# A change to a kernel

A Trainium2 kernel in raw Bass. Each change is traced through the code before it is run; then its result is given, and at the end why.

## The inputs

From the reference program:

~~~python
D_MODEL = 1024
BATCH = 1
SEQ = 256
DEPTH = 2
F32 = jnp.float32
EPS = 1e-6
MEM_LEN = 256
MAX_POS_OFFSET = 1024
SSM_WIDTH = 512
SSM_GROUP = 16
SSM_GROUPS = SSM_WIDTH // SSM_GROUP
SSM_STATE = 64
DT_MIN = 1e-3
DT_MAX = 1e-1
ATT_HEAD_DIM = 64
ATT_SLOTS = 4
DIL_PAIRS = ((128, 1), (512, 4), (2048, 16))
N_DIL = len(DIL_PAIRS)
ATT_HEADS = ATT_SLOTS * N_DIL
ATT_WIDTH = ATT_HEADS * ATT_HEAD_DIM
ATT_OUT = ATT_SLOTS * ATT_HEAD_DIM
BLOCK = 128
ROPE_THETA = 10000.0
X_HEADS = 4
X_HEAD_DIM = 128
X_WIDTH = X_HEADS * X_HEAD_DIM
N_BRANCH = 3
IN_COLS = SSM_WIDTH + 3 * ATT_WIDTH + X_WIDTH + N_BRANCH * D_MODEL
D_FF = 2816
N_EXPERTS = 8
TOP_K = 2
D_FF_EXPERT = 3584
N_DENSE = (DEPTH + 1) // 2
N_MOE = DEPTH // 2
kernel_name = 'hybrid_s5_dilated_memory_moe_block'
~~~

The reference program's inputs, by name, type and shape:

~~~text
x: float32 [1, 256, 1024]
mem: float32 [1, 256, 1024]
positions: int32 [1, 256]
norm_mix: float32 [2, 1024]
w_in: float32 [2, 1024, 6400]
ssm_a_re: float32 [2, 32, 64]
ssm_a_im: float32 [2, 32, 64]
ssm_log_dt: float32 [2, 32]
ssm_b_re: float32 [2, 32, 64, 16]
ssm_b_im: float32 [2, 32, 64, 16]
ssm_c_re: float32 [2, 32, 16, 64]
ssm_c_im: float32 [2, 32, 16, 64]
ssm_d: float32 [2, 512]
ssm_w_glu: float32 [2, 512, 1024]
w_ssm_out: float32 [2, 512, 1024]
att_q_norm: float32 [2, 64]
att_k_norm: float32 [2, 64]
w_att_out: float32 [2, 256, 1024]
norm_mem: float32 [2, 1024]
w_mem_kv: float32 [2, 1024, 1024]
mem_q_norm: float32 [2, 128]
mem_k_norm: float32 [2, 128]
w_mem_out: float32 [2, 512, 1024]
w_o: float32 [2, 1024, 1024]
norm_ffn: float32 [2, 1024]
ffn_w_gate: float32 [1, 1024, 2816]
ffn_w_up: float32 [1, 1024, 2816]
ffn_w_down: float32 [1, 2816, 1024]
moe_w_router: float32 [1, 1024, 8]
moe_w_gate: float32 [1, 8, 1024, 3584]
moe_w_up: float32 [1, 8, 1024, 3584]
moe_w_down: float32 [1, 8, 3584, 1024]
~~~

## The kernel

This version passes the check below. Parts that the changes do not touch are left out, as marked.

~~~python
import math
from contextlib import ExitStack
import numpy as np
import concourse.bass as bass
from concourse import mybir
F32 = mybir.dt.float32
F32R = mybir.dt.float32r
I32 = mybir.dt.int32
ALU = mybir.AluOpType
ACT = mybir.ActivationFunctionType
AX = mybir.AxisListType
P = 128
BANK = 512
NEG = -1e30
EPS = 1e-6
# ... lines 16 to 21 left out
def decoder_trunk(nc, x_in, mem_in, positions, norm_mix, w_in, a_re, a_im, log_dt, b_re, b_im,
# ... lines 23 to 25 left out
    _, SEQ, D = x_in.shape
    MEM = mem_in.shape[1]
    L = norm_mix.shape[0]
    C = SEQ // P
# ... lines 30 to 33 left out
    SSM = GROUPS * GCH
    KS = SSM // P
    NJ = GROUPS * STATE // P
    HALF = SEQ // 2
    NV = NJ // 4
    HD = g_q.shape[1]
    SLOTS = w_att_out.shape[1] // HD
    DIL = (1, 4, 16)
    SPAN = 128
    NG = len(DIL)
    HEADS = NG * SLOTS
    AW = HEADS * HD
    XD = g_mq.shape[1]
    XW = w_mem_kv.shape[2] // 2
    XH = XW // XD
    Q0, K0, V0, MQ0, GATE0 = SSM, SSM + AW, SSM + 2 * AW, SSM + 3 * AW, SSM + 3 * AW + XW
# ... lines 50 to 68 left out
    def sem(name):
        if name not in sems:
            sems[name] = ctx.enter_context(nc.semaphore(name))
        return sems[name]
    def buffers(stack):
        return lambda name, shape, dt=F32: stack.enter_context(nc.sbuf_tensor(name, shape, dt))
    with ctx:
        sb = buffers(ctx)
        ps = ctx.enter_context(nc.psum_tensor("ps", [P, 8, BANK], F32))
# ... lines 78 to 98 left out
        before = sb("before", [P, P])
        ramp_i = sb("ramp_i", [P, SEQ], I32)
        ramp = sb("ramp", [P, SEQ])
        NPAR = 3 * L * KD + L * KS + 2 * L
# ... lines 103 to 106 left out
        gmq = par[:, NPAR - 2 * L:NPAR].rearrange("p (g l) -> p l g", g=2)
        ss = sb("ss", [P, 4])
        rs = sb("rs", [P, 4])
        half_neg = sb("half_neg", [P, 64])
# ... lines 111 to 126 left out
        gT = mb("gT", [P, KS, SEQ])
# ... lines 128 to 130 left out
        gT_hi = renamed("gT_hi", [P, KS, SEQ], F32R)
# ... lines 132 to 139 left out
        rqk = mb("rqk", [P, C, 2 * HEADS])
        rqk2 = mb("rqk2", [P, C, 2 * HEADS])
# ... lines 142 to 173 left out
        qkT = lb("qkT", [P, 2, HEADS // 2, SEQ])
# ... lines 175 to 178 left out
        qmT = lb("qmT", [P, XH, SEQ])
        kmT = lb("kmT", [P, XH, MEM])
# ... lines 181 to 214 left out
        def flat(t):
            names = "abcd"[:len(t.shape) - 1]
            return t[:].rearrange(f"p {' '.join(names)} -> p ({' '.join(names)})")
# ... lines 218 to 229 left out
        TABLE_PIECES = ((0, 4), (4, NJ))
# ... lines 231 to 293 left out
        USES, MIDDLE = tile_uses()
        SSM_COLS = 6
        def mixer_use(l, i):
            name, count = USES[i]
            return sem(name), count + l * {"columns_done": COL_TILES}.get(name, MIDDLE)
        ATT_UNITS = C * SLOTS
# ... lines 300 to 346 left out
        def _(sp):
            def load(n, src, shift=0, blocks_=None, cols_=slice(None)):
                if n >= R:
# ... lines 350 to 352 left out
                    else:
                        name, count = USES[i]
                        sp.wait_ge(sem(name), count + (0 if n < BASE[1] + R else {"columns_done": COL_TILES}.get(name, MIDDLE)))
# ... lines 356 to 443 left out
        def _(pool):
            built = sem("pool_chain")
            n = [0]
            def chain(ins):
                n[0] += 1
                ins.then_inc(built, 1)
                pool.wait_ge(built, n[0])
# ... lines 451 to 504 left out
            nc.gpsimd.memset(half_neg[:], -0.5)
# ... lines 506 to 513 left out
            for i in range(HD // 2):
                nc.gpsimd.memset(invf[:, i:i + 1], float(np.float32(10000.0) ** np.float32(-i / (HD // 2))))
# ... lines 516 to 531 left out
            for l in range(L):
                for qk, g in enumerate((g_q, g_k)):
                    pool.dma_start(gqk[:, l, qk, :], g[l:l + 1, :].to_broadcast([P, HD])).then_inc(params, 16)
            def rsqrt_mean(dst, src, count, of, done, eps=EPS):
                pool.wait_ge(*of)
                chain(nc.gpsimd.tensor_scalar(src, src, 1.0 / count, eps, ALU.mult, ALU.add))
                nc.gpsimd.tensor_tensor(dst, src, half_neg[:, 0:src.shape[1]], ALU.pow).then_inc(done, 1)
            rsqrt_mean(rs[:, 0:C], ss[:, 0:C], D, (sem("mem_squared"), 1), sem("mem_rs"))
            for l in range(L):
# ... lines 541 to 543 left out
                if l == 0:
                    pool.wait_ge(sem("phase_ready"), 2)
                    second_output(0)
                for v in range(NV):
                    if l == 0 and v == 1:
                        pool.wait_ge(sem("rope_ready"), 1)
                        pool.wait_ge(params, 16 * 2 * L)
                        rotary_gains(0)
# ... lines 552 to 558 stand in the diff
                    w = wv[v % 2]
                    pool.wait_ge(sem("states_turned"), NV * l + v + 1)
                    nc.gpsimd.tensor_tensor(w[:, :, 0, :], wc[:, :, 0, :], wp[:, :, 1, :], ALU.subtract)
                    nc.gpsimd.tensor_tensor(w[:, :, 1, :], wc[:, :, 1, :], wp[:, :, 0, :], ALU.add).then_inc(
                        sem("states_ready"), 1)
                rsqrt_mean(flat(scale_mq), rm[:, 0].rearrange("p c h -> p (c h)"), 1, (sem("mq_squared"), l + 1),
                           sem("mq_rs"), XD * EPS)
# ... lines 566 to 573 left out
        def _(pe):
# ... lines 575 to 592 left out
            acc = [0]
# ... lines 594 to 602 left out
            def part(n, i, tiles, lhs, k_tile, width=BANK, between=None):
                pair = 2 * (acc[0] % 2)
                if acc[0] >= 2 and i == 0:
                    pe.wait_ge(sem("columns_used"), acc[0] - 1)
# ... lines 607 to 623 left out
            def out_half_part(n, i, half, between=None):
                if i == 0:
                    pe.wait_ge(sem("columns_used"), acc[0] + half - 1)
# ... lines 627 to 639 left out
            def mixer(l):
# ... lines 641 to 679 left out
                def scan_inputs():
                    pe.wait_ge(sem("columns_used"), acc[0])
# ... lines 682 to 684 left out
                def in_half(k, between=None):
                    t, i = in_halves[k]
                    part(n_in + 2 * t, i, 2, inputs_split, KT, between=between)
                def step_of(t, shape):
                    return t.rearrange(shape, m=2)
                def direct_matrix():
                    pe.wait_ge(sem("mT_zero"), l + 1)
                    if l > 0:
                        pe.wait_ge(sem("bu_used"), NV * l + 1)
# ... lines 694 to 699 left out
                def rotated_input(v):
                    if v == l:
                        pe.wait_ge(sem("mT_ready"), l + 1)
                    if v > 0:
                        pe.wait_ge(sem("bu_used"), NV * l + v)
                    if v >= 2:
                        pe.wait_ge(sem("y_used"), KS * l + v - 1)
                    for r in range(2):
                        col = SEQ + r * HALF
                        for late in range(2):
                            for s, j in enumerate(visit_groups(v)):
# ... lines 711 to 720 left out
                def direct_output(v):
                    if v < NV - 1:
                        pe.wait_ge(sem("bu_used"), NV * l + v + 2)
# ... lines 724 to 726 left out
                def state_output(v):
# ... lines 728 to 730 left out
                    pe.wait_ge(sem("states_ready"), NV * l + v + 1)
                    for m, by in enumerate((cT, cT2)):
                        for r in range(2):
                            for s, j in enumerate(visit_groups(v)):
# ... lines 735 to 737 left out
                    last.then_inc(sem("y_done"), 1)
                in_half(0, scan_inputs)
                pe.wait_ge(sem("transposed_used"), tr[0])
                if l == 0:
                    direct_matrix()
                    in_half(1)
                    rotated_input(0)
                else:
                    rotated_input(0)
                    in_half(1)
                    direct_matrix()
                for k in range(2, 2 * SSM_COLS):
                    in_half(k)
                    if k in INPUT_AFTER[l]:
                        rotated_input(INPUT_AFTER[l].index(k) + 1)
                    if k in OUTPUT_AFTER[l]:
                        state_output(OUTPUT_AFTER[l].index(k))
# ... lines 755 to 767 stand in the diff
                        c, hd = (u - ATT_UNITS) // 2, (u - ATT_UNITS) % 2 * 2
                        for i in range(2):
                            last = nc.tensor.matmul(ps[:, 4, i * MEM:(i + 1) * MEM], qmT[:, hd + i, c * P:(c + 1) * P],
                                                    kmT[:, hd + i, :], start=True, stop=True)
                        return last
                    c, s = u // SLOTS, u % SLOTS
                    nk = (c + 1) * P
                    for g in range(NG):
                        hd = g * SLOTS + s
                        o = HD * (hd % 2)
                        bank, col = 4 + g * nk // BANK, g * nk % BANK
                        last = nc.tensor.matmul(ps[:, bank, col:col + nk], qkT[o:o + HD, 0, hd // 2, c * P:(c + 1) * P],
                                                qkT[o:o + HD, 1, hd // 2, 0:nk], start=True, stop=True)
# ... lines 781 to 787 left out
                def weigh_values(u):
                    nb = blocks_of(u)
                    for b in range(nb):
                        if u >= ATT_UNITS:
                            hd, kc = (u - ATT_UNITS) % 2 * 2 + b // 2, b % 2
                            o, v = 2 * P + b // 2 * XD, kv[:, kc, XW + hd * XD:XW + (hd + 1) * XD]
                            first, end = kc == 0, kc == 1
                        else:
                            c, s = u // SLOTS, u % SLOTS
                            g, kc = b // (c + 1), b % (c + 1)
                            o, vo = 2 * P, V0 + (g * SLOTS + s) * HD
                            v = z[:, kc, vo:vo + HD]
# ... lines 800 to 803 left out
                def narrow_rows(c, weights=None):
                    pair, width = 2 * (acc[0] % 2), COLS - IN_FULL * BANK
                    if weights is None:
                        pe.wait_ge(sem("columns_used"), acc[0] - 1)
                        weights = split_weights(n_in + LAST_IN + 2, width, 1)
                    w_hi, w_lo = weights
                    for k in range(KD):
                        if c == 0 and k == KD // 2:
                            split_half(2)
                        t = slice(c * P, (c + 1) * P)
# ... lines 814 to 819 left out
                for s in range(UNITS + 2):
# ... lines 821 to 833 left out
                    if s < len(FILL):
# ... lines 835 to 839 left out
                        elif t == "transposes":
                            pe.wait_ge(sem("glu_done"), l + 1)
                            pe.wait_ge(sem("columns_used"), acc[0] - 1)
# ... lines 843 to 866 left out
                for half in range(2):
                    pair = 2 * (acc[0] % 2)
                    pe.wait_ge(sem("columns_used"), acc[0] - 1)
# ... lines 870 to 879 left out
                part(n + 4, 0, 1, omT, KS, between=lambda: block_pairs(merged, 0, KT, (sem("merged_ready"), 2 * l + 1)))
# ... lines 881 to 1125 left out
        def _(act):
            emptied = [0]
            cols = [0]
            def from_batch(moves):
                act.wait_ge(sem("transposed"), emptied[0] + 1)
                for dst, src, scale in moves(ps[:, 4 + emptied[0] % 4, :]):
                    last = nc.scalar.activation(dst, src, ACT.Copy, scale=scale)
                emptied[0] += 1
                last.then_inc(sem("transposed_used"), 1)
            def pairs(dst, q, gain=None):
                def moves(b):
                    if gain is None:
                        return [(dst[:, q:q + 2, :], b.rearrange("p (k t) -> p k t", k=2), 1.0)]
                    return [(dst[:, q + i, :], b[:, i * SEQ:(i + 1) * SEQ], gain(q + i)) for i in range(2)]
                return moves
            split_tiles = [0]
            def weights_high(l, count=1):
                for _ in range(count):
                    m = split_tiles[0]
                    split_tiles[0] += 1
                    i = m - l * MIX_TILES
                    n = BASE[l] + i
                    act.wait_ge(full[n % R], 16 * (n // R + 1))
                    if i >= 2:
                        act.wait_ge(*mixer_use(l, i - 2))
                    for o in TILE_HALVES:
                        nc.scalar.activation(hi_m[:, m % 2, o], ring[:, n % R, o], ACT.Copy).then_inc(
                            sem("mixer_hi_ready"), 1)
            def take_columns(dst):
                act.wait_ge(sem("columns_done"), cols[0] + 1)
                pair = 2 * (cols[0] % 2)
                for c in range(C):
                    last = nc.scalar.activation(dst[:, c, :], ps[:, pair + c, 0:dst.shape[2]], ACT.Copy,
                                                scale=rs[:, 2 + c:3 + c])
                cols[0] += 1
                last.then_inc(sem("columns_used"), 1)
            def sum_squares(slot, src, done, junk=h):
# ... lines 1163 to 1165 left out
                last.then_inc(sem(done), 1)
            def state_steps(l):
# ... lines 1168 to 1170 left out
                nc.scalar.activation(s[:, 5, :], s[:, 9, :], ACT.Sin, scale=-1.0, bias=half_pi[0:NJ, :])
                nc.scalar.activation(s[:, 8, :], s[:, 4, :], ACT.Sin).then_inc(sem("step_ready"), 1)
            def coefficients_moves(b):
                n = len(COEFFICIENTS)
                return [(spT[:, 0:n, :], b[:, 0:n * NJ].rearrange("p (i j) -> p i j", i=n), 1.0)]
            def input_matrix_moves(dst, r, b):
                return [(dst[:, :, r, :], b.rearrange("p (q s) -> p q s", q=4), 1.0)]
            def output_matrix_moves(r, b):
# ... lines 1179 to 1186 stand in the diff
                                         bias=half_pi[:]).then_inc(sem("rotation_ready"), 1)
            def mixer(l):
                if l > 0:
                    act.wait_ge(sem("x_ready"), l)
                if l == 0:
                    act.wait_ge(sem("par_transposed"), 1)
                    nc.scalar.activation(par[:], ps[:, 0, 0:NPAR], ACT.Copy).then_inc(sem("par_ready"), 1)
                    act.wait_ge(sem("par_ready"), 1)
                    for q in range(0, KD, 2):
                        if q == KD // 2:
                            weights_high(0)
                        act.wait_ge(sem("transposed"), emptied[0] + 1)
                        b = ps[:, 4 + emptied[0] % 4, :]
                        for i in range(2):
                            last = nc.scalar.activation(xT_hi[:, q + i, :], b[:, i * SEQ:(i + 1) * SEQ], ACT.Copy,
                                                        scale=gains[:, 1, 0, q + i:q + i + 1])
                        last.then_inc(sem("memT_hi_ready"), 1)
                        emptied[0] += 1
                    weights_high(0)
                    for q in range(0, KD, 2):
                        act.wait_ge(sem("memT_low"), q // 2 + 1)
                        nc.scalar.activation(memT[:, q:q + 2, :], ps[:, 4 + q // 2 % 4, :].rearrange(
                            "p (k t) -> p k t", k=2), ACT.Copy).then_inc(sem("transposed_used"), 1)
                    act.wait_ge(lrates[l], 16 * 3)
                    nc.scalar.activation(dt16[:], dt16[:], ACT.Exp).then_inc(sem("dt_ready"), 1)
                    weights_high(l)
                else:
                    sum_squares(2, x, "x_squared", z)
                    weights_high(l)
                def input_transposed():
                    for q in range(0, KD, 2):
                        act.wait_ge(sem("transposed"), emptied[0] + 1)
                        b = ps[:, 4 + emptied[0] % 4, :]
                        for i in range(2):
                            last = nc.scalar.activation(in_hi[:, q + i, :], b[:, i * SEQ:(i + 1) * SEQ], ACT.Copy,
                                                        scale=gains[:, 0, l, q + i:q + i + 1])
                        last.then_inc(sem("input_hi_ready"), 1)
                        emptied[0] += 1
                def take_memory(half):
                    act.wait_ge(sem("mem_rs"), 1)
                    act.wait_ge(sem("columns_done"), cols[0] + 1)
                    for c in range(C):
                        last = nc.scalar.activation(kv[:, c, half * BANK:(half + 1) * BANK],
                                                    ps[:, 2 * (cols[0] % 2) + c, :], ACT.Copy, scale=rs[:, c:c + 1])
# ... lines 1231 to 1237 left out
                else:
# ... lines 1239 to 1241 left out
                    weights_high(l)
# ... lines 1243 to 1246 left out
                    from_batch(coefficients_moves)
                    weights_high(l)
                    act.wait_ge(sem("x_loaded"), 16)
                    sum_squares(2, x, "x_squared", z)
                weights_high(l)
                take_memory(1)
                if l > 0:
                    tables(l)
                weights_high(l)
                if l == 0:
                    for dst in (bT, bT2):
                        for r in range(2):
                            from_batch(lambda b: input_matrix_moves(dst, r, b))
                act.wait_ge(sem("x_rs"), 2 * l + 1)
                take_columns(z[:, :, 0:BANK])
                if l == 0:
                    act.wait_ge(sem("zeros_ready"), 1)
                    for r in range(2):
                        from_batch(lambda b: output_matrix_moves(r, b))
                for q in range(0, KS, 2):
                    from_batch(pairs(uT, q))
                weights_high(l)
                if l == 0:
                    weights_high(l)
                def take_direct():
                    act.wait_ge(sem("direct_done"), l + 1)
                    for g in range(4):
                        rows = slice(32 * g, 32 * g + 32)
                        last = nc.scalar.activation(mT[rows, :, rows], ps[rows, 6, 0:P].rearrange("p (q c) -> p q c", q=4),
                                                    ACT.Copy)
                    last.then_inc(sem("mT_ready"), 1)
                if l == 0:
                    take_direct()
                if l == 0:
                    act.wait_ge(sem("rope_angle_ready"), 1)
                    nc.scalar.activation(rope[:, 1], ang[:], ACT.Sin)
                    nc.scalar.activation(rope[:, 0], turns[:], ACT.Sin, scale=-1.0,
                                         bias=half_pi[:]).then_inc(sem("rope_ready"), 1)
                    act.wait_ge(sem("transposed_used"), batches_to(0, "c"))
                    for dst, i in ((cT2, 6), (c2_tmps[0], 7)):
# ... lines 1287 to 1294 stand in the diff
                            last = nc.scalar.activation(scrap(c, hd), src[:, c, o + hd * dim:o + (hd + 1) * dim],
                                                        ACT.Square, accum_out=sums(c, hd))
                    return last
# ... lines 1298 to 1306 stand in the diff
                    if k == 2 and l > 0:
                        take_direct()
                    if k in (2, 4, 6):
                        act.wait_ge(sem("columns_used"), cols[0])
                    if k == 3:
                        head_squares(kv, 0, XD, XH, lambda c, hd: rm[:, 1, c, hd:hd + 1],
                                     lambda c, hd: xT_hi[:, XH + hd, c * XD:(c + 1) * XD]).then_inc(sem("mk_squared"), 1)
                    if k in (4, 5):
                        qk_squares(0, k - 4)
                    if k in (6, 7):
                        last = qk_squares(1, k - 6)
                        if k == 7:
                            last.then_inc(sem("qk_squared"), 1)
                    if k == 9:
                        act.wait_ge(sem("mk_rs"), l + 1)
                        for c in range(C):
                            for hd in range(XH):
# ... lines 1324 to 1343 stand in the diff
                weights_high(l)
                for s in range(UNITS + 2):
                    if 1 <= s <= UNITS:
                        w = (4 if s > ATT_UNITS else NG * ((s - 1) // SLOTS + 1)) * P
                        act.wait_ge(sem("slot_done"), (UNITS + 2) * l + s + 1)
                        nc.scalar.activation(pT[:, 0:w], flat_banks(6, 2)[:, 0:w], ACT.Copy).then_inc(
                            sem("probsT_ready"), 1)
                    if s < ATT_UNITS:
                        w = NG * (s // SLOTS + 1) * P
                        act.wait_ge(sem("max_ready"), UNITS * l + s + 1)
                        nc.scalar.activation(pr[:, s % 2, 0:w], sc[:, s % 2, 0:w], ACT.Exp, scale=-1.0,
                                             bias=stat[:, s, 0:1], accum_out=stat[:, s, 1:2]).then_inc(
                                                 sem("probs_ready"), 1)
                    elif s < UNITS:
                        c, hd = (s - ATT_UNITS) // 2, (s - ATT_UNITS) % 2 * 2
                        act.wait_ge(sem("max_ready"), UNITS * l + s + 1)
                        for i in range(2):
                            last = nc.scalar.activation(
                                pr[:, s % 2, i * MEM:(i + 1) * MEM], ps[:, 4, i * MEM:(i + 1) * MEM], ACT.Exp,
                                scale=scale_mq[:, c, hd + i:hd + i + 1], bias=rm[:, 0, c, hd + i:hd + i + 1],
                                accum_out=rm[:, 1, c, hd + i:hd + i + 1])
                        last.then_inc(sem("probs_ready"), 1)
                    if s < AHEAD - 1:
                        weights_high(l)
                    if s < len(FILL):
# ... lines 1369 to 1377 left out
                        elif t == "transposes":
                            act.wait_ge(sem("columns_done"), cols[0] + 1)
                            pair = 2 * (cols[0] % 2)
                            nc.scalar.activation(flat(soT_hi), flat_banks(pair, 2), ACT.Copy).then_inc(
                                sem("soT_hi_ready"), 1)
                            cols[0] += 1
                        elif t == IN_FULL:
                            act.wait_ge(sem("columns_used"), cols[0])
                            take_columns(z[:, :, IN_FULL * BANK:COLS])
                        elif t != "out" and i == 1:
# ... lines 1388 to 1390 left out
                def branch_gate(b, done):
                    o = slice(GATE0 + b * D, GATE0 + (b + 1) * D)
                    nc.scalar.activation(z[:, :, o], z[:, :, o], ACT.Sigmoid).then_inc(sem(done), 1)
# ... lines 1394 to 1396 left out
                def operand_high(dst, q):
                    act.wait_ge(sem("transposed"), emptied[0] + 1)
                    b = ps[:, 4 + emptied[0] % 4, :]
                    nc.scalar.activation(dst[:, q:q + 2, :], b.rearrange("p (k t) -> p k t", k=2),
                                         ACT.Copy).then_inc(sem("xT_hi_ready"), 1)
# ... lines 1402 to 1419 left out
            def hi_part(src, src_full, m, shift, after=True, up=None):
# ... lines 1421 to 1425 left out
                nc.scalar.activation(hi[:, m % H, :], src, ACT.Copy).then_inc(sem("hi_ready"), 1)
            def dense():
# ... lines 1428 to 1431 left out
                for half in range(2):
                    act.wait_ge(sem("columns_done"), COL_TILES - 1 + half)
                    split(half, 0, False, 1)
                    for q in range(half * KT, (half + 1) * KT, 2):
                        act.wait_ge(sem("transposed"), emptied[0] + 1)
                        b = ps[:, 4 + emptied[0] % 4, :]
                        for i in range(2):
                            last = nc.scalar.activation(hT_hi[:, q + i, :], b[:, i * SEQ:(i + 1) * SEQ], ACT.Copy,
                                                        scale=gains[:, 2, 0, q + i:q + i + 1])
# ... lines 1441 to 1445 left out
                def silu(gate_done, bank=0):
                    act.wait_ge(sem("split_used"), gate_done)
                    for c in range(C):
                        o = slice(c * 256, (c + 1) * 256)
                        last = nc.scalar.activation(gate_act[:, o], ps[:, bank + c, 0:256], ACT.Silu,
                                                    scale=rs[:, 2 + c:3 + c])
                    last.then_inc(sem("silu_done"), 1)
                def act_hi(f, dst=aT_hi, bank=2):
                    act.wait_ge(sem("actT_done"), f)
                    nc.scalar.activation(dst[:, 0:BANK], ps[:, bank, :], ACT.Copy).then_inc(sem("aT_hi_ready"), 1)
# ... lines 1456 to 1504 left out
            def experts():
# ... lines 1506 to 1526 left out
                def gathered_high(pair, odd, half):
                    k = slice(half * KT, (half + 1) * KT)
                    act.wait_ge(sem("xe_scaled"), 2 * pair + 1 + half)
                    nc.scalar.activation(xe_hi[:, k], xe[:, k, odd * P:(odd + 1) * P], ACT.Copy).then_inc(
                        sem("xe_hi_ready"), 1)
                def expert(pair, odd, last_one):
# ... lines 1533 to 1540 left out
                    def act_hi(a, down_done, dst=aT_hi):
                        act.wait_ge(sem("actT_done"), a)
                        act.wait_ge(sem("split_used"), down_done)
                        nc.scalar.activation(dst[:, 0:BANK], ps[:, 2, :], ACT.Copy).then_inc(sem("aT_hi_ready"), 1)
# ... lines 1545 to 1566 left out
                    if last_one:
                        rest = slice(BANK, D)
                        act.wait_ge(sem("y_half_done"), e // NE + 1)
                        nc.scalar.activation(y_hi[:, 0:BANK], ps[:, 4, :], ACT.Copy).then_inc(sem("y_half_hi_ready"), 1)
                    act.wait_ge(sem("split_used"), M + s0 + MOE_TILES)
                    nc.scalar.activation(y_hi[:, rest], flat_banks(4, 2)[:, rest], ACT.Copy).then_inc(
# ... lines 1573 to 1597 left out
        def _(dve):
            done = sem("vector_chain")
            n = [0]
            V = nc.vector
            def chain(ins):
                n[0] += 1
                ins.then_inc(done, 1)
                dve.wait_ge(done, n[0])
# ... lines 1606 to 1636 left out
            def operand_low(dst, k0, k1, batch):
                for q in range(k0, k1, 2):
# ... lines 1639 to 1641 left out
                    V.tensor_tensor(dst[1][:, q:q + 2, :], b.rearrange("p (k t) -> p k t", k=2),
                                    dst[0][:, q:q + 2, :].bitcast(F32), ALU.subtract).then_inc(
# ... lines 1644 to 1781 left out
            def ssm(l):
                if l > 0:
                    weights_low(l)
                for v in range(NV):
# ... lines 1786 to 1789 left out
                    dve.wait_ge(sem("bu_done"), NV * l + v + 1)
# ... lines 1791 to 1794 left out
                    dve.wait_ge(sem("bu_used"), NV * l + v + 1)
                    w = wv[v % 2]
                    if v >= 2:
                        dve.wait_ge(sem("y_done"), NV * l + v - 1)
                    V.tensor_tensor(w[:, :, 0, :], wa[:, :, 0, :], wb[:, :, 1, :], ALU.add)
                    chain(V.tensor_tensor(w[:, :, 1, :], wa[:, :, 1, :], wb[:, :, 0, :], ALU.subtract))
                    if v > 0:
                        dve.wait_ge(sem("states_ready"), NV * l + v)
                    if l == 0 and v > 0:
                        skip_path(l, v - 1)
                    for s, j in enumerate(visit_groups(v)):
                        for r in range(2):
                            last = V.tensor_tensor_scan(wp[:, s, r, :], spT[:, 1, j:j + 1].to_broadcast([P, HALF]),
                                                        w[:, s, r, :], 0.0, ALU.mult, ALU.add)
                    n[0] += 1
                    last.then_inc(done, 1)
                    weights_low(l)
                    if l > 0 and v > 0:
                        skip_path(l, v - 1)
                    dve.wait_ge(done, n[0])
                    V.tensor_tensor(wc[:], wp[:], spread(cos, 2, 2), ALU.mult)
                    V.tensor_tensor(wp[:], wp[:], spread(sin, 2, 2), ALU.mult).then_inc(sem("states_turned"), 1)
                dve.wait_ge(sem("states_turned"), NV * (l + 1))
                V.tensor_tensor(w[:, :, 0, :], wc[:, :, 0, :], wp[:, :, 1, :], ALU.subtract)
                V.tensor_tensor(w[:, :, 1, :], wc[:, :, 1, :], wp[:, :, 0, :], ALU.add).then_inc(sem("states_ready"), 1)
                if l > 0:
                    weights_low(l)
            def skip_path(l, q):
                dve.wait_ge(sem("y_done"), NV * l + q + 1)
                if q == 0:
                    dve.wait_ge(params, 16 * 2 * L)
                V.scalar_tensor_tensor(out=gT[:, q, :], in0=uT[:, q, :], scalar=dsk[:, l, q:q + 1],
                                       in1=ps[:, 6 + q % 2, 0:SEQ], op0=ALU.mult,
                                       op1=ALU.add).then_inc(sem("y_used"), 1)
            def attention_inputs(l):
                dve.wait_ge(sem("rgain_ready"), l + 1)
                dve.wait_ge(sem("states_turned"), NV * (l + 1))
                a, b = turned[:, 0], turned[:, 1]
                a_, b_ = (t.rearrange("p c (h d) -> p c h d", d=HD) for t in (a, b))
                lo_, hi_ = slice(0, HD // 2), slice(HD // 2, HD)
# ... lines 1835 to 1842 stand in the diff
                    chain(last)
                    dve.wait_ge(sem("qk_squared"), l + 1)
                    by_head = own.rearrange("p c (h d) -> p c h d", d=HD)
                    V.tensor_tensor(by_head[:, :, :, lo_], a_[:, :, :, lo_], b_[:, :, :, hi_], ALU.subtract)
                    return V.tensor_tensor(by_head[:, :, :, hi_], b_[:, :, :, lo_], a_[:, :, :, hi_], ALU.add)
                def norm(i):
                    by_head = z[:, :, Q0 + i * AW:Q0 + (i + 1) * AW].rearrange("p c (h d) -> p c h d", d=HD)
                    dve.wait_ge(sem("qk_rs"), l + 1)
                    V.tensor_tensor(by_head, by_head, spread(rqk2[:, :, i * HEADS:(i + 1) * HEADS], 3, HD),
# ... lines 1852 to 1862 stand in the diff
                norm(1)
                weights_low(l)
            def attention(l):
                def take(u):
                    if u >= ATT_UNITS:
                        c, hd = (u - ATT_UNITS) // 2, (u - ATT_UNITS) % 2 * 2
                        chain(V.reciprocal(rm2[:, 1, c, hd:hd + 2], rm[:, 1, c, hd:hd + 2]))
                        return V.tensor_tensor(omem[:, c, hd * XD:(hd + 2) * XD].rearrange("p (h d) -> p h d", d=XD),
                                               ps[:, 5, 2 * P:BANK].rearrange("p (h d) -> p h d", d=XD),
                                               spread(rm2[:, 1, c, hd:hd + 2], 2, XD), ALU.mult)
                    c, s = u // SLOTS, u % SLOTS
                    chain(V.reciprocal(stat[:, u, 2:3], stat[:, u, 1:2]))
                    return V.tensor_scalar(oatt[:, c, s * HD:(s + 1) * HD], ps[:, 5, 2 * P:2 * P + HD],
# ... lines 1876 to 1878 left out
                for s in range(UNITS + 2):
# ... lines 1880 to 1884 left out
                    if s < ATT_UNITS:
# ... lines 1886 to 1889 left out
                        last = V.scalar_tensor_tensor(
                            out=sc[:, s % 2, 0:w], in0=ps[:, 4:6, :].rearrange("p b n -> p (b n)")[:, 0:w],
                            scalar=-HD ** -0.5, in1=mask[:, c * NG * P:c * NG * P + w], op0=ALU.mult, op1=ALU.subtract)
# ... lines 1893 to 1895 left out
                    elif s < UNITS:
                        c, hd = (s - ATT_UNITS) // 2, (s - ATT_UNITS) % 2 * 2
                        last = V.tensor_reduce(rm2[:, 0, c, hd:hd + 2], ps[:, 4, :].rearrange("p (h m) -> p h m", m=MEM),
# ... lines 1899 to 1901 left out
                        V.scalar_tensor_tensor(out=rm[:, 0, c, hd:hd + 2], in0=rm2[:, 0, c, hd:hd + 2], scalar=-1.0,
                                               in1=scale_mq[:, c, hd:hd + 2], op0=ALU.mult,
# ... lines 1904 to 1908 left out
                    if s == GLU_AT // 2:
                        dve.wait_ge(sem("gT_hi_ready"), l + 1)
                        V.tensor_tensor(flat(gT_lo), flat(gT), flat(gT_hi).bitcast(F32), ALU.subtract).then_inc(
# ... lines 1912 to 1919 left out
                    if s >= 1 and FILL[s - 1][0] == "transposes":
                        dve.wait_ge(sem("soT_hi_ready"), l + 1)
                        pair = 2 * ((SOUT_COL - 1) % 2)
                        V.tensor_tensor(flat(soT_lo), ps[:, pair:pair + 2, :].rearrange("p b n -> p (b n)"),
                                        flat(soT_hi).bitcast(F32), ALU.subtract).then_inc(sem("columns_used"), 1)
# ... lines 1925 to 1927 left out
            def gated(b, half):
# ... lines 1929 to 1931 left out
                dst = merged[:, :, half * BANK:(half + 1) * BANK] if b == 0 else g
                V.tensor_tensor(dst, ps[:, pair:pair + 2, :], g, ALU.mult).then_inc(sem("columns_used"), 1)
# ... lines 1934 to 1942 left out
            def residual(l, half):
# ... lines 1944 to 1947 left out
                V.tensor_tensor(x[:, :, o], ps[:, pair:pair + 2, :], x[:, :, o], ALU.add).then_inc(
# ... lines 1949 to 2108 left out
            def experts():
# ... lines 2110 to 2128 left out
                def add_rows(e_here, e, order=ADD_BY_ROWS):
                    dve.wait_ge(sem("added"), 4 * e + 1)
                    for i, (c, half) in enumerate(order):
                        o = slice(half * BANK, (half + 1) * BANK)
                        dve.wait_ge(sem("combined"), 4 * e + i + 1)
                        V.scalar_tensor_tensor(x[:, c, o], ps[:, ADD_BANKS[2 * c + half], :],
                                               gate[:, c, bass.ds(e_here, 1)], x[:, c, o], ALU.mult,
                                               ALU.add).then_inc(sem("added"), 1)
# ... lines 2137 to 2247 left out
~~~

## The check

Each version is built for the chip and then run in the instruction-level simulator with its race detector on. The run must end, and the outputs must be finite and agree with the reference within bounds. A version can fail by a data race, a semaphore race, a deadlock, NaN or inf, wrong values, a read of memory that it has not written, or a refusal by the build. The simulator fills memory that was never written with NaN and refuses most reads of bytes that still belong to an earlier tile.

## Change 1, to the kernel above

~~~diff
--- before.py
+++ after.py
@@ -552,7 +552,14 @@
                     if v == 2:
                         rsqrt_mean(rm2[:, 1].rearrange("p c h -> p (c h)"), rm[:, 1].rearrange("p c h -> p (c h)"), XD,
                                    (sem("mk_squared"), l + 1), sem("mk_rs"))
-                    if v == 3:
+                    if v == 3 and l == 0:
+                        pool.wait_ge(sem("qk_squared"), 1)
+                        chain(nc.gpsimd.tensor_scalar(flat(rqk), flat(rqk), 1.0 / HD, EPS, ALU.mult, ALU.add))
+                        for heads, done in ((slice(0, HEADS), "q_rs"), (slice(HEADS, 2 * HEADS), "qk_rs")):
+                            nc.gpsimd.tensor_tensor(rqk2[:, :, heads], rqk[:, :, heads],
+                                                    half_neg[:, 0:C * HEADS].rearrange("p (c h) -> p c h", c=C),
+                                                    ALU.pow).then_inc(sem(done), 1)
+                    elif v == 3:
                         rsqrt_mean(flat(rqk2), flat(rqk), HD, (sem("qk_squared"), l + 1), sem("qk_rs"))
                     if v == NV - 1:
                         continue
@@ -755,13 +762,21 @@
                 def head_blocks(src, o, count, wait):
                     for i in range(0, count, 2):
                         batch([src[:, c, o + (i + d) * P:o + (i + d + 1) * P] for d in range(2) for c in range(C)], wait)
+                all_columns = acc[0]
+                if l == 0:
+                    in_half(2 * SSM_COLS)
+                    pe.wait_ge(sem("y_used"), KS)
                 head_blocks(z, Q0, HEADS // 2, (sem("qk_ready"), 2 * l + 1))
                 head_blocks(kv, 0, XH, (sem("mk_ready"), l + 1))
-                all_columns = acc[0]
-                def keys_and_memory_queries():
+                def keys():
                     head_blocks(z, Q0 + AW, HEADS // 2, (sem("qk_ready"), 2 * l + 2))
+                def memory_queries():
                     head_blocks(z, MQ0, XH, (sem("columns_used"), all_columns))
-                in_half(2 * SSM_COLS, keys_and_memory_queries)
+                if l == 0:
+                    memory_queries()
+                    keys()
+                else:
+                    in_half(2 * SSM_COLS, lambda: (keys(), memory_queries()))
                 pe.wait_ge(sem("transposed_used"), tr[0])
                 def scores(u):
                     if u >= ATT_UNITS:
@@ -1179,8 +1194,9 @@
                 v = b.rearrange("p (j g c) -> p j g c", g=2, c=GCH)
                 return [(cT[g * STATE:(g + 1) * STATE, :, r, g * GCH:(g + 1) * GCH],
                          v[g * STATE:(g + 1) * STATE, :, g, :], 1.0 - 2.0 * r) for g in range(2)]
-            def tables(l):
-                for piece, (j0, j1) in enumerate(TABLE_PIECES):
+            def tables(l, pieces=range(2)):
+                for piece in pieces:
+                    j0, j1 = TABLE_PIECES[piece]
                     act.wait_ge(sem("phase_ready"), 2 * l + piece + 1)
                     nc.scalar.activation(table(sintab, j0, j1), table(sintab, j0, j1), ACT.Sin, scale=TWO_PI)
                     nc.scalar.activation(table(costab, j0, j1), table(costab, j0, j1), ACT.Sin, scale=-TWO_PI,
@@ -1287,8 +1303,9 @@
                         for j in range(NJ):
                             last = nc.scalar.activation(dst[:, j], cT[:, j], ACT.Copy, scale=spT[:, i, j:j + 1])
                     last.then_inc(sem("second_products_ready"), 1)
-                    weights_high(l)
-                    tables(l)
+                    tables(l, (0,))
+                    weights_high(l, 2)
+                    tables(l, (1,))
                 def head_squares(src, o, dim, heads, sums, scrap, rows=range(C)):
                     for c in rows:
                         for hd in range(heads):
@@ -1298,9 +1315,17 @@
                 def qk_squares(i, c):
                     return head_squares(z, Q0 + i * AW, HD, HEADS, lambda c, hd: rqk[:, c, i * HEADS + hd:i * HEADS + hd + 1],
                                         lambda c, hd: xT_hi[:, 3 * c + hd // 4, hd % 4 * HD:(hd % 4 + 1) * HD], (c,))
+                def queries_normed(c):
+                    act.wait_ge(sem("q_rs"), 1)
+                    for hd in range(HEADS):
+                        own = z[:, c, Q0 + hd * HD:Q0 + (hd + 1) * HD]
+                        last = nc.scalar.activation(own, own, ACT.Copy, scale=rqk2[:, c, hd:hd + 1])
+                    last.then_inc(sem("queries_normed"), 1)
                 for k in range(1, 2 * SSM_COLS):
-                    if l > 0 or k > 2:
+                    if l > 0 or k > 3:
                         weights_high(l)
+                    if l == 0 and k == 11:
+                        queries_normed(1)
                     if k % 2 == 0:
                         n = k // 2
                         take_columns(z[:, :, n * BANK:(n + 1) * BANK])
@@ -1324,20 +1349,39 @@
                                 kk = kv[:, c, hd * XD:(hd + 1) * XD]
                                 last = nc.scalar.activation(kk, kk, ACT.Copy, scale=rm2[:, 1, c, hd:hd + 1])
                         last.then_inc(sem("mk_ready"), 1)
-                act.wait_ge(sem("y_used"), KS * (l + 1))
-                nc.scalar.activation(flat(gT), flat(gT), ACT.Gelu_apprx_tanh).then_inc(sem("gelu_ready"), 1)
-                act.wait_ge(sem("gelu_ready"), l + 1)
-                nc.scalar.activation(flat(gT_hi), flat(gT), ACT.Copy).then_inc(sem("gT_hi_ready"), 1)
-                take_columns(z[:, :, SSM_COLS * BANK:(SSM_COLS + 1) * BANK])
-                for i in range(0, HEADS // 2, 2):
-                    from_batch(pairs(qkT[:, 0], i))
-                for i in range(0, XH, 2):
-                    from_batch(pairs(kmT, i, lambda k: gmq[:, l, 1:2]))
-                weights_high(l)
-                for i in range(0, HEADS // 2, 2):
-                    from_batch(pairs(qkT[:, 1], i))
-                for i in range(0, XH, 2):
-                    from_batch(pairs(qmT, i, lambda k: gmq[:, l, 0:1]))
+                    if l == 0 and k == 10:
+                        queries_normed(0)
+                def gelu():
+                    act.wait_ge(sem("y_used"), KS * (l + 1))
+                    nc.scalar.activation(flat(gT), flat(gT), ACT.Gelu_apprx_tanh).then_inc(sem("gelu_ready"), 1)
+                def glu_operand_high():
+                    act.wait_ge(sem("gelu_ready"), l + 1)
+                    nc.scalar.activation(flat(gT_hi), flat(gT), ACT.Copy).then_inc(sem("gT_hi_ready"), 1)
+                def take_heads(dst, count, gain=None):
+                    for i in range(0, count, 2):
+                        from_batch(pairs(dst, i, gain))
+                memory_keys = (kmT, XH, lambda k: gmq[:, l, 1:2])
+                memory_queries = (qmT, XH, lambda k: gmq[:, l, 0:1])
+                last_columns = z[:, :, SSM_COLS * BANK:(SSM_COLS + 1) * BANK]
+                if l == 0:
+                    act.wait_ge(sem("states_ready"), NV)
+                    take_columns(last_columns)
+                    weights_high(l)
+                    gelu()
+                    take_heads(qkT[:, 0], HEADS // 2)
+                    take_heads(*memory_keys)
+                    take_heads(*memory_queries)
+                    take_heads(qkT[:, 1], HEADS // 2)
+                    glu_operand_high()
+                else:
+                    gelu()
+                    glu_operand_high()
+                    take_columns(last_columns)
+                    take_heads(qkT[:, 0], HEADS // 2)
+                    take_heads(*memory_keys)
+                    weights_high(l)
+                    take_heads(qkT[:, 1], HEADS // 2)
+                    take_heads(*memory_queries)
                 head_squares(z, MQ0, XD, XH, lambda c, hd: rm[:, 0, c, hd:hd + 1],
                              lambda c, hd: cT[:, (c * XH + hd) * 2:(c * XH + hd + 1) * 2].rearrange(
                                  "p j r c -> p (j r c)")).then_inc(sem("mq_squared"), 1)
@@ -1835,8 +1879,10 @@
                 def rotate(i):
                     dve.wait_ge(sem("columns_used"), COL_TILES * l + 2 + (3, 4)[i])
                     own = z[:, :, Q0 + i * AW:Q0 + (i + 1) * AW]
-                    for r, t in enumerate((a, b)):
-                        for c in range(C):
+                    for c in range(C):
+                        if l == 0 and i == 0:
+                            dve.wait_ge(sem("queries_normed"), c + 1)
+                        for r, t in enumerate((a, b)):
                             last = V.tensor_tensor(t[:, c, :].rearrange("p (h d) -> p h d", d=HD),
                                                    own[:, c, :].rearrange("p (h d) -> p h d", d=HD),
                                                    spread(rgain[:, i, r, c, :], 1, HEADS), ALU.mult)
@@ -1852,11 +1898,15 @@
                                     ALU.mult).then_inc(sem("qk_ready"), 1)
                 if l == 0:
                     weights_low(l)
-                chain(rotate(0))
-                if l > 0:
+                if l == 0:
+                    rotate(0).then_inc(sem("qk_ready"), 1)
+                    skip_path(l, NV - 1)
+                    dve.wait_ge(sem("qk_ready"), 1)
+                else:
+                    chain(rotate(0))
                     weights_low(l)
-                skip_path(l, NV - 1)
-                norm(0)
+                    skip_path(l, NV - 1)
+                    norm(0)
                 chain(rotate(1))
                 if l > 0:
                     weights_low(l)
~~~

### Trace

1. The hunks in order.
 - Pool, v == 3, l == 0: `rqk` is scaled in place, then two `pow` halves go into `rqk2`, signalling `q_rs` and `qk_rs`.
 - PE: for l == 0, `in_half(12)` moves ahead of the head transposes, a wait `y_used >= KS` is added, and memory queries come before keys.
 - ACT `tables`: takes a list of pieces.
 - ACT after the second products: piece 0, two `weights_high`, piece 1.
 - ACT loop: weights from k = 4 instead of 3 at l == 0, and `queries_normed` at k = 10 and 11.
 - ACT tail: reordered at l == 0, touching `z`, `gT`, `gT_hi`, `qkT`, `kmT`, `qmT`.
 - DVE `rotate`: c becomes the outer loop, with waits on `queries_normed`.
 - DVE: at l == 0 `norm(0)` goes and `rotate(0)` signals `qk_ready`.

2. Constants: NJ = 32*64/128 = 16, NV = 4, KS = 4, C = 2, HEADS = 12, HD = 64, XH = 4. Q0 = 512, keys start at 1280, MQ0 = 2816, GATE0 = 3328. `scan_inputs` waits `columns_used >= acc[0]` inside `in_half(0)` and needs column 0, so column 0 is complete by then. Halves 0 and 1 therefore fit column 1, halves 10 and 11 column 6, and half 12 the first half of column 7. This agrees with ACT taking column n at k = 2n.

3. Pool operands. `rqk[:, :, heads]` is [128, 2, 12]; `half_neg[:, 0:24]` viewed with c=2 has the same shape, inside its 64 columns. All are SBUF operands, so the GpSimd bar on PSUM is not met. `chain` waits for the in-place scaling before either `pow` reads. The halves write disjoint bytes. `qk_rs` becomes 1 here and 2 at l = 1 through `rsqrt_mean`, matching `dve.wait_ge(sem("qk_rs"), l + 1)`. Closed.

4. Does `queries_normed` read settled data? Query columns 512..1279 come from columns 1 and 2, taken at k = 2 and 4, each followed by `act.wait_ge(sem("columns_used"), cols[0])`. The squares that read them finish before `qk_squared` at k = 7; Pool waits for that before `q_rs`. The scale `rqk2[:, c, hd:hd + 1]` is a [128, 1] pointer, the form already used for `kk`. Closed by `act.wait_ge(sem("q_rs"), 1)`.

5. Can the `q_rs` wait at k = 10 close a cycle? Pool reaches v == 3 after `states_turned >= 3`, thus after DVE v = 2, which needs `rotated_input(2)` and `y_done >= 2`. By k = 10 ACT has issued the weights of k = 4..10. `INPUT_AFTER` and `OUTPUT_AFTER` are left out. The existing wait on `mk_rs` at k = 9 already needs `states_turned >= 2`; the new one needs one more trip. An unseen schedule placing `rotated_input(2)` or `state_output(1)` very late would block it. No printed line shows that.

6. Weight counts. Before: one ahead of `tables` plus k = 3..11, ten in all. After: two plus k = 4..11, ten again. The tail keeps one. DVE keeps one `weights_low` before `rotate(0)` and one after `norm(1)` at l == 0. Tile numbering holds.

7. Does the second early `weights_high` block piece 1? It waits for the use of the tile two earlier, half 1 or 2 by the alignment of step 2. Half 1 precedes `rotated_input(0)`; half 2 follows it, and that needs only `mT_ready`, already signalled by `take_direct`. DVE at v = 0 can use the first table piece (0, 4), which is now built before the two weight tiles. The low parts lie partly in left-out lines, but four trips of DVE must cover halves up to about 11, so the low part of half 2 cannot sensibly wait for v = 1. No cycle shows.

8. PE tail at l == 0. Half 12 uses the pair for acc = 9 (two memory columns and columns 0..6), banks 2 and 3, and needs `columns_used >= 8`, column 5, taken at k = 10. Its weights come from the ACT loop or from the tail call, which stands before `gelu()`. Its low part comes at the latest after `norm(1)`. Does DVE reach that without PE transposes? `rotate(0)`, `skip_path(3)`, `rotate(1)` and `norm(1)` wait on ACT, Pool and `y_done`. State output 3 is in the loop ahead of half 12. So no ring closes.

9. PSUM: `qk_ready` = 1 now precedes `skip_path(l, 3)`, which reads bank 7. Transposes use banks 4..7. Could a transpose overwrite y or collide there? `pe.wait_ge(sem("y_used"), KS)` stands before the first `head_blocks`, and 4 is signalled only by that read. The Trainium skill requires ordering two engines by bank and quadrant; this wait supplies it.

10. Batch order. PE: queries 3, memory keys 2, memory queries 2, keys 3. ACT: `qkT[:, 0]` 3, `kmT` 2, `qmT` 2, `qkT[:, 1]` 3. They match. At l = 1 keys precede memory queries on both sides. `all_columns` is 9 at l == 0 in either place, since batches leave `acc` alone. MQ0..3328 ends in column 6, and `take_columns(last_columns)` brings `columns_used` to 9 before any take of the heads. Closed.

11. ACT waits `states_ready >= 4`. Pool signals 1..3, and DVE signals 4 after `dve.wait_ge(sem("states_ready"), NV * l + v)` at v = 3, so no other increment can meet it. DVE's v = 3 needs input 3 and weights that ACT has issued in its loop. The column 6 write now precedes the `y_used` wait. If `z` shared bytes with state buffers this could matter; the layout is left out and nothing printed shows it.

12. `gelu` keeps `y_used >= 4`, and `glu_operand_high` keeps `gelu_ready >= 1`; DVE waits `gT_hi_ready` before the low part. `qkT` and the `cT` scrap of `head_squares` are still written after `y_used`. The square over MQ reads `z` after ACT has waited for transposes that themselves waited on `columns_used >= 9`. Closed.

13. DVE `rotate(0)`: c = 0 waits for 1, c = 1 for 2, as ACT signals. `chain(last)` follows the last of four products, on an in-order queue, before `a_` and `b_` are read. The Trainium skill says a same-engine read after write needs a wait. `turned` is overwritten by `rotate(1)` only after `dve.wait_ge(sem("qk_ready"), 1)`. `qk_ready` counts 1, 2 at l = 0 and 3, 4 at l = 1, as PE expects.

14. Values: a per-head scalar commutes with the rotation, which works within a head, and `rgain` is applied as before. Each query is normed once at l == 0 and by `norm(0)` at l = 1. At l = 1 the writes to `rqk` follow the reads at l = 0 through `q_rs`, and through `qk_rs`, `qk_ready` and the transposes.

15. Weighing: no certain fault. The riskiest new access is the transposes into bank 7 after the early `qk_ready`, closed by `pe.wait_ge(sem("y_used"), KS)`. What remains is a cycle or an aliasing conflict through left-out lines (steps 5, 7, 11). The forecast is a pass.

Verdict before the run: it passes the check (chance of passing: 82 in 100).

### Result

The version passed the check. It also gave the right result on a Trainium2 chip.

## Why change 1 passed

A near version failed with a data race:

~~~text
PsumBankConflict: PSUM bank conflict (core 0): PE WRITE(ps) and the earlier DVE READ(ps) both use PSUM bank 7, partitions 0-31, and nothing orders them: the earlier instruction is DVE instruction #234 and engine PE is only synchronized with DVE instructions through #233.
[cut]
~~~

From that version to this one:

~~~diff
--- before.py
+++ after.py
@@ -766,4 +766,5 @@
                 if l == 0:
                     in_half(2 * SSM_COLS)
+                    pe.wait_ge(sem("y_used"), KS)
                 head_blocks(z, Q0, HEADS // 2, (sem("qk_ready"), 2 * l + 1))
                 head_blocks(kv, 0, XH, (sem("mk_ready"), l + 1))
~~~

At l == 0 the change makes `rotate(0).then_inc(sem("qk_ready"), 1)` signal before `skip_path(l, NV - 1)`. In the kernel before the change, `skip_path(l, NV - 1)` stood ahead of `norm(0)`, which carried that signal, so the wait of the query transposes on `qk_ready` also covered the skip path's PSUM read.

With q = 3 that read is `ps[:, 6 + q % 2, 0:SEQ]`, bank 7. Transpose batches rotate through banks 4 to 7. After the change `qk_ready` >= 1 no longer says that bank 7 has been read. `pe.wait_ge(sem("y_used"), KS)` says it: KS is 4, and the fourth `y_used` increment of l == 0 is attached to that read.

The near version lacks only this line. Its message says that PE's write and DVE #234's read of bank 7 are unordered, with PE synchronized only through #233. Likely #233 is the last add of `rotate(0)` and #234 the skip path's `scalar_tensor_tensor`; the message names neither in the source.

The rule is the Trainium skill's PSUM page: two engines must be ordered by bank and quadrant. The message reports the same rule. The near version on a chip is not run.

The trace in hindsight. The forecast was right. Step 9 decided it: it found the skip path's read of bank 7 after the early `qk_ready` and closed it with the `y_used` wait, the line the near version lacks.

Steps 5, 7 and 11 rested partly on left-out lines: the input schedule, the placement of the low parts of the weights, and the memory layout. Step 7's "about 11" was a guess. The pass settles for this version that the simulator met no deadlock and reported no conflict there; the correct result on the chip is separate evidence.

To carry over. When a semaphore increment is moved ahead of an instruction that it used to follow, list which PSUM reads the old position covered, and check that the engine rewriting those banks is still ordered after each such read, as here by a wait on that read's own semaphore.
